# A change to a kernel

A Trainium2 kernel in raw Bass. Each change is traced through the code before it is run; then its result is given, and at the end why.

## The inputs

From the reference program:

~~~python
D_MODEL = 1024
BATCH = 1
SEQ = 512
DEPTH = 1
DEC_BATCH = 8
DEC_SEQ = 4
PAST_LEN = 4096
PAGE_SIZE = 128
N_BRANCH = 4
BRANCH_W = D_MODEL // N_BRANCH
GDN_H = 4
GDN_DK = 64
GDN_DV = BRANCH_W // GDN_H
HG_H = 4
HG_DK = 64
HG_DV = BRANCH_W // HG_H
SSD_H = 8
SSD_P = BRANCH_W // SSD_H
SSD_N = 64
SSD_G = 2
ML_H = 4
ML_DK = 64
ML_DV = BRANCH_W // ML_H
CONV_K = 4
CHUNK = 64
D_FF = -(-8 * D_MODEL // (3 * 256)) * 256
EPS = 1e-6
NEG = -1e30
GDN_CONV_W = 2 * GDN_H * GDN_DK + GDN_H * GDN_DV
SSD_CONV_W = SSD_H * SSD_P + 2 * SSD_G * SSD_N
IN_SPLITS = (GDN_CONV_W, GDN_H * GDN_DV, GDN_H, GDN_H,
             HG_H * HG_DK, HG_H * HG_DK, HG_H * HG_DV, HG_H * HG_DV,
             SSD_H * SSD_P, SSD_CONV_W, SSD_H,
             ML_H * ML_DK, ML_H * ML_DK, ML_H * ML_DV, ML_H * ML_DV, ML_H, ML_H,
             N_BRANCH * D_MODEL)
kernel_name = 'hybrid_gdn_hgrn2_ssd_mlstm_step'
~~~

The reference program's inputs, by name, type and shape:

~~~text
x_prompt: float32 [1, 512, 1024]
x_sample: float32 [8, 4, 1024]
c_prompt: float32 [1, 1024]
c_sample: float32 [8, 1024]
state_gdn: float32 [1, 8, 4, 64, 64]
state_gdn_conv: float32 [1, 8, 3, 768]
state_hgrn: float32 [1, 8, 4, 64, 64]
state_ssd: float32 [1, 8, 8, 64, 32]
state_ssd_conv: float32 [1, 8, 3, 512]
state_mlstm_c: float32 [1, 8, 4, 64, 64]
state_mlstm_n: float32 [1, 8, 4, 64]
state_mlstm_m: float32 [1, 8, 4]
ada_w: float32 [1, 1024, 6144]
ada_b: float32 [1, 6144]
norm1_w: float32 [1, 1024]
norm2_w: float32 [1, 1024]
w_in: float32 [1, 1024, 7960]
gdn_conv_w: float32 [1, 4, 768]
gdn_conv_b: float32 [1, 768]
gdn_a_log: float32 [1, 4]
gdn_dt_bias: float32 [1, 4]
gdn_norm_w: float32 [1, 64]
hg_lb_logits: float32 [1, 256]
hg_norm_w: float32 [1, 64]
ssd_conv_w: float32 [1, 4, 512]
ssd_conv_b: float32 [1, 512]
ssd_a_log: float32 [1, 8]
ssd_dt_bias: float32 [1, 8]
ssd_d: float32 [1, 8]
ssd_norm_w: float32 [1, 256]
ml_b_i: float32 [1, 4]
ml_b_f: float32 [1, 4]
ml_norm_w: float32 [1, 64]
w_branch: float32 [1, 4, 256, 1024]
w_out: float32 [1, 1024, 1024]
ffn_w_in: float32 [1, 1024, 5632]
ffn_w_out: float32 [1, 2816, 1024]
final_norm_w: float32 [1024]
~~~

## The kernel

This version passes the check below. Parts that the changes do not touch are left out, as marked.

~~~python
from contextlib import ExitStack
import numpy as np
import concourse.bass as bass
from concourse import mybir
F32 = mybir.dt.float32
F32R = mybir.dt.float32r
U32 = mybir.dt.uint32
ALU = mybir.AluOpType
ACT = mybir.ActivationFunctionType
AX = mybir.AxisListType
P = 128
D = 1024
KD = D // P
T = 512
B0, C0, SCR = 5120, 8704, 11264
NB, ND = 8, 4
NS = NB * ND
TA = T + NS
HN = TA // 2
NT = T // P
FF = 2816
KF = FF // P
DK = 64
# ... lines 24 to 33 left out
GQ, GK, GV, GZ, HQ, HF, HI, HG, SZ, SX, SB, SC, MQ, MK, MV, MO = 0, 2, 4, 6, 8, 10, 12, 14, 16, 18, 20, 21, 22, 24, 26, 28
BR = [GV, GV + 1, HI, HI + 1, SX, SX + 1, MV, MV + 1]
CONV_G, CONV_S = [0, 1, 2, 3, 4, 5], [18, 19, 20, 21]
R_G, R_S, R_M, NR, R_I, R_B = 4, 32, 64, 96, 96, 100
T_G, T_S, T_M, NCOL = 0, 4, 12, 16
# ... lines 39 to 42 left out
Z_TILES = [2 * g + c for g in Z_ORDER for c in range(2)]
LAG = 8
PIECE = KF // 2 * P
M_GATE = len(Z_TILES)
M_WOUT = M_GATE + 4 * KD
M_FFA = M_WOUT + KD
# ... lines 49 to 74 left out
class Chain:
    def __init__(self, sem, stages):
        self.sem, self.stages = sem, stages
        self.at = {(t, name): n for n, (t, name, _) in enumerate(stages)}
# ... lines 79 to 82 left out
    def after(self, eng, t, name):
        eng.wait_ge(self.sem, self.at[(t, name)] + 1)
# ... lines 85 to 210 left out
    at = {c: 0 for c in chains}
# ... lines 212 to 298 left out
def trunk(nc, A, O):
    ctx = ExitStack()
    with ctx:
        ctx.enter_context(nc.allow_non_contiguous_dma(reason="state vectors, a few KB"))
        def sb(name, shape):
            return ctx.enter_context(nc.sbuf_tensor(name, shape, F32))
        def sem(name):
            return ctx.enter_context(nc.semaphore(name))
        ps = ctx.enter_context(nc.psum_tensor("ps", [P, 8, 512], F32))
# ... lines 308 to 321 left out
        MTr = sb("MTr", [P, TA])
        kg = sb("kg", [P, 2, TA])
        S_g = sb("S_g", [P, 2, DK])
        S_h = sb("S_h", [P, 2, DK])
        S_s = sb("S_s", [P, 4, 32])
        S_cn = sb("S_cn", [P, 2, 2, DK])
        S_c, S_n = S_cn[:, 0], S_cn[:, 1]
        Q_n = sb("Q_n", [P, 2, NB])
# ... lines 330 to 332 left out
        twice = [("ring", [P, R, SLOT]),
# ... lines 334 to 336 left out
                 ("high", [P, KD, TA])]
        guards = [nc.sbuf_tensor(name, shape, F32) for name, shape in twice]
        ring, hT, pj, scr, _ = (g.__enter__() for g in guards)
        for g in reversed(guards):
            g.__exit__(None, None, None)
        ring_parts, hT_parts, pj_parts, scr_parts, h_hi = (ctx.enter_context(nc.sbuf_tensor(name + "_parts", shape, F32R)) for name, shape in twice)
# ... lines 343 to 349 left out
        Q_s, Q_g, Q_h, Q_c = (pj[:, f:f + 2, :].rearrange("k a n -> k (a n)")[:, 0:1024].rearrange("k (p b v) -> k p b v", p=2, b=NB)
# ... lines 351 to 373 left out
        h_lo = hT_parts[:, :, :]
# ... lines 375 to 382 left out
        f_hi = [pj_parts[:, i, :] for i in range(8)] + [h_hi[:, i, :] for i in range(8)] + [h_lo[:, i, :] for i in range(KF - 16)]
# ... lines 384 to 388 left out
        def piece(m):
            if m < M_GATE:
                n, e = first["z"] + m // 2, m % 2
                return n, ring[:, n % R, :].rearrange("p (k c) -> p k c", k=KD)[:, :, e * P:(e + 1) * P]
            if m < M_WOUT:
                n, e = first["gate"] + (m - M_GATE) // 2, m % 2
                return n, ring[:, n % R, :].rearrange("p (k e c) -> p k e c", k=KD, e=2)[:, :, e, :]
            if m < M_FFA:
                n, e = first["wout"] + (m - M_WOUT) // 2, m % 2
                return n, ring[:, n % R, :].rearrange("p (k c) -> p k c", k=KD)[:, :, e * P:(e + 1) * P]
            if m < M_FFB:
                n, e = first["ffa"] + (m - M_FFA) // 2, m % 2
                return n, ring[:, n % R, :].rearrange("p (k e c) -> p k e c", k=KD, e=2)[:, :, e, :]
            n = first["ffb"] + m - M_FFB
            return n, ring[:, n % R, 0:PIECE].rearrange("p (k c) -> p k c", c=P)
        def parts(m):
            n = KD if m < M_FFB else KF // 2
            return (b[m % 2][:, 0:n * P].rearrange("p (k c) -> p k c", c=P) for b in (w_hi, w_lo))
# ... lines 407 to 416 left out
        d_q = {n: sem(f"d_q_{n}") for n in ("gdn", "hgrn", "ssd", "mlstm")}
# ... lines 418 to 420 left out
        w_split_hi, w_split = sem("w_split_hi"), sem("w_split")
        w_done = sem("w_done")
        gate_read = sem("gate_read")
        act_hi, act_split = sem("act_hi"), sem("act_split")
        normed = sem("normed")
        high_done = sem("high_done")
        z_ready = sem("z_ready")
        q_out = {n: sem(f"q_out_{n}") for n in ("ssd", "gdn", "hgrn", "mlstm")}
# ... lines 429 to 437 left out
        x_done, x_read = sem("x_done"), sem("x_read")
        tile_read = sem("tile_read")
        lin_done, lin_read = sem("lin_done"), sem("lin_read")
        stored = sem("stored")
        pre_s, gdn_s, hgrn_s, rest_s, mid_s = sem("pre"), sem("gdn"), sem("hgrn"), sem("rest"), sem("mid")
# ... lines 443 to 449 left out
        hgrn = Chain(hgrn_s, [s for t in (PRE, *PAIRS) for s in hgrn_stages(t)])
        rest = Chain(rest_s, [s for t in (PRE, *tiles) for s in ssd_stages(t)] + [s for t in tiles for s in mlstm_stages(t)])
        order = shared_order({"g": gdn.stages, "h": hgrn.stages, "s": rest.stages})
        mid = [("mod2", "dve")]
        for n in range(4):
            mid += [(f"o_sq{n}", "dve"), (f"o_ss{n}", "pe"), (f"o_rs{n}", "act")]
        mid += [("up", "pe"), ("upc", "dve"), ("ss2", "pe"), ("rs2", "act"), ("ffa", "pe"), ("ffac", "dve"), ("ss3", "pe"),
                ("rs3", "act"), ("cols3", "pe"), ("colc3", "dve")]
        mid = Chain(mid_s, [(0, n, e) for n, e in mid])
        phases = [("ada1", 8), ("window", len(MIX_ORDER) + 16), ("z", len(Z_ORDER)), ("gate", 16), ("wout", 4), ("ffa", 22), ("ffb", 16)]
# ... lines 460 to 476 left out
        tiles_before = {"wout": 0, "ffa": 8, "ffb": 30}
        def landed(eng, slot, n):
            if isinstance(n, int):
# ... lines 480 to 484 left out
        def _(sp):
# ... lines 486 to 492 left out
            def load(kind, slot, idx):
# ... lines 494 to 508 left out
                elif kind == "ffa":
# ... lines 510 to 540 left out
            for at, c0, w in ((R_G, C_GA, 4), (R_S, C_DT, 8), (R_M, C_MF, 4), (R_B, C_GB, 4), (R_I, C_MI, 4)):
                sp.dma_start(wsm[:, :, at:at + w], kp("w_in")[:, :, c0:c0 + w]).then_inc(d_wsm, 16)
            for at, name, c in ((R_G, "gdn_dt_bias", 0), (R_S, "ssd_dt_bias", 0), (R_M, "ml_b_f", 0),
                                (R_G, "gdn_a_log", 1), (R_S, "ssd_a_log", 1), (R_M, "ml_b_i", 2)):
# ... lines 545 to 548 left out
            for n in range(8, len(loads)):
# ... lines 550 to 556 left out
                if n == 11:
                    pre.after(sp, 0, "xc7")
                    sp.dma_start(x_out, part(0, KD * TA)).then_inc(d_xout, 16)
                    sp.dma_start(s_hist[0:3 * NB, :], A["state_ssd_conv"][0].rearrange("b k c -> (b k) c")).then_inc(d_hist, 16)
                    pre.after(sp, 0, "norm1")
                    sp.wait_ge(d_xout, 16)
                    sp.dma_start(g_hist[0:3 * NB, :], A["state_gdn_conv"][0].rearrange("b k c -> (b k) c")).then_inc(d_hist, 16)
                if n == 14:
                    for p in range(2):
                        for q in range(2):
                            at, h = slice(q * DK, (q + 1) * DK), 2 * p + q
                            for Qx, name, d in ((Q_g, "state_gdn", "gdn"), (Q_h, "state_hgrn", "hgrn")):
                                sp.dma_start(Qx[at, p], A[name][0, :, h].rearrange("b k v -> k b v")).then_inc(d_q[d], 16)
                            sp.dma_start(Q_n[at, p, :], A["state_mlstm_n"][0, :, h].rearrange("b k -> k b")).then_inc(d_q["mlstm"], 16)
# ... lines 571 to 573 left out
            rest.after(sp, NT, "s_statec")
            for p in range(2):
                for q in range(2):
                    sp.dma_start(Q_c[q * DK:(q + 1) * DK, p], A["state_mlstm_c"][0, :, 2 * p + q].rearrange("b k v -> k b v")).then_inc(d_q["mlstm"], 16)
            stored_at = [0]
            def store(dst, src):
                sp.dma_start(dst, src).then_inc(stored, 16)
                stored_at[0] += 16
            def heads(dst, S):
                for p in range(2):
                    for q in range(2):
                        store(dst[2 * p + q], S[q * DK:(q + 1) * DK, p])
            def qheads(dst, S, name):
                for p in range(2):
                    for q in range(2):
                        sp.dma_start(dst[:, 2 * p + q].rearrange("b k v -> k b v"), S[q * DK:(q + 1) * DK, p]).then_inc(q_out[name], 16)
            def lift_weights(d):
                if d >= 2:
                    sp.wait_ge(lin_done, 4 * (d - 1))
                sp.dma_start(wb_slot[d % 2], A["w_branch"][0].rearrange("n (k p) c -> p (n k) c", p=P)[:, :, d * P:(d + 1) * P]).then_inc(d_wb[d % 2], 16)
            for g in range(2):
# ... lines 595 to 624 stand in the diff
            for idx in range(R):
                sp.wait_ge(w_split, M_GATE + 2 * (counts["gate"] - R + idx) + 2)
                load("wout", slot_of("wout", idx), idx)
                if idx % 2 == 0:
                    lift_weights(6 + idx // 2)
            for idx in range(R):
                sp.wait_ge(w_split, M_WOUT + 2 * idx + 2)
                load("ffa", slot_of("ffa", idx), idx)
            with sp.Fori(0, 4) as i:
                for r in range(R):
                    sp.wait_ge(w_split, i * (2 * R) + (M_FFA + 2 * r + 2))
                    load("ffa", slot_of("ffa", r), i * R + (R + r))
            for idx in range(5 * R, counts["ffa"]):
                sp.wait_ge(w_split, M_FFA + 2 * (idx - R) + 2)
                load("ffa", slot_of("ffa", idx), idx)
            for idx in range(R):
                sp.wait_ge(w_split, M_FFB - 2 * (R - idx) + 2)
                load("ffb", slot_of("ffb", idx), (idx % 2, idx // 2))
            with sp.Fori(0, 3) as i:
                for r in range(R):
                    sp.wait_ge(w_split, i * R + (M_FFB + r + 1))
                    load("ffb", slot_of("ffb", r), (r % 2, i * 2 + (2 + r // 2)))
            for t in range(NT + 1):
# ... lines 648 to 650 left out
                store(O[0][0, t * P:(t + 1) * P, :] if t < NT else O[1].rearrange("b t d -> (b t) d"), yt)
            sp.wait_ge(stored, stored_at[0])
            for name, n in (("ssd", 8), ("gdn", 4), ("hgrn", 4), ("mlstm", 4)):
# ... lines 654 to 657 left out
        def _(pool):
# ... lines 659 to 663 left out
            for S in (S_g, S_h, S_s):
                pool.memset(S[:, :, :], 0.0)
            pool.memset(S_cn[:, :, :, :], 0.0)
            pool.drain().then_inc(zeroed, 1)
            for chain, name, tl, po, so, d in ((gdn, "g_tailc", g_tail, O[3], O[11], d_tail_g), (rest, "s_tailc", s_tail, O[6], O[14], d_tail_s)):
                chain.after(pool, PRE, name)
                pool.dma_start(po[0, 0], tl[NS - 3:NS, :]).then_inc(d, 16)
                for b in range(NB):
                    r0 = NS + ND * b + 1
                    pool.dma_start(so[0, b], tl[r0:r0 + 3, :]).then_inc(d, 16)
        @block.tensor
        def _(pe):
# ... lines 676 to 691 left out
            pre.after(pe, 0, "ctc")
            for d in range(KD):
# ... lines 694 to 700 left out
                for h in range(2):
                    last = mm(ps[:, 4 + h, 0:HN], ones, hT[:, d, h * HN:(h + 1) * HN], d == 0, d == KD - 1)
# ... lines 703 to 710 left out
            def sum_squares(d, n):
                pe.wait_ge(squared, n + d + 1)
                for h in range(2):
                    last = mm(ps[:, 4 + h, 0:HN], ones, pair_buf[d % 2][:, h * HN:(h + 1) * HN], d == 0, d == KD - 1)
                last.then_inc(summed, 1)
            def three(out, wh, wl, hi, lo, start, stop):
                mm(out, wh, hi, start, False)
                mm(out, wl, hi, False, False)
                return mm(out, wh, lo, False, stop)
            def unit_part(u, part_):
# ... lines 721 to 724 left out
                if kind == "mix":
# ... lines 726 to 728 left out
                    wh, (_, wl) = mix_hi(e), mix_weights(v, e)
                    for k in range(4 * e, 4 * e + 4):
                        if v == 0 and h == 0:
                            pe.wait_ge(h_split, k + 2)
                        c = slice(h * HN, (h + 1) * HN)
                        last = three(ps[:, bank, 0:HN], wh[:, k % 4, :], wl[:, k % 4, :], h_hi[:, k, c], h_lo[:, k, c], k == 0, k == KD - 1)
# ... lines 735 to 752 left out
            def half(q):
                return slice(q * DK, (q + 1) * DK)
            def block(t, j, b):
                return slice((t + j) * P + b * DK, (t + j) * P + (b + 1) * DK)
# ... lines 757 to 762 left out
            def q_products(bank, col, Qt, qs):
                for p in range(2):
                    for b in range(NB):
                        for q in range(2):
                            at = col + p * NS + ND * b
                            last = mm(ps[half(q), bank + q, at:at + ND], Qt[half(q), p, b, :], qs[half(q), p, ND * b:ND * b + ND],
                                      False, p == 1 and b == NB - 1)
                return last
            def gdn_pe():
# ... lines 772 to 776 left out
                for n in range(4):
                    gdn.begin(pe, PRE, f"g_l2_{n}")
                    for h in range(2):
                        last = mm(ps[:, 4 + h, 0:HN], b64, part(544 * n, TA)[:, h * HN:(h + 1) * HN])
# ... lines 781 to 783 left out
                for t in PAIRS[:-1]:
                    c = slice(t * P, (t + 2) * P)
# ... lines 786 to 790 left out
                    if t == 0:
                        rest.after(pe, PRE, "s_rcolc2")
                    for j in range(2):
                        for p in range(2):
                            at = slice(j * 256 + p * P, j * 256 + (p + 1) * P)
# ... lines 796 to 850 left out
                c = slice(T, TA)
# ... lines 852 to 922 left out
                outputs(t, 4, lambda h: g_u[0:w, h * DK:(h + 1) * DK], D_, S_g, Q_g, qs, 0).then_inc(gdn_s, 1)
# ... lines 924 to 1038 left out
            def hgrn_pe():
# ... lines 1040 to 1045 left out
                for t in PAIRS[:-1]:
# ... lines 1047 to 1080 left out
                    for n, S in enumerate((S_h, S_h1, S_h2, S_h3)):
                        j, b = n // 2, n % 2
                        for p in range(2):
                            for q in range(2):
                                col = j * P + p * DK
                                last = mm(ps[half(q), 6 + b, col:col + DK], S[half(q), p, :], f(hQ)[half(q), p, block(0, j, b)], False, j == 1 and p == 1)
# ... lines 1087 to 1089 left out
                c = slice(T, TA)
# ... lines 1091 to 1106 left out
                outputs(t, 6, lambda h: hV[0:w, h * DK:(h + 1) * DK], hD[0:w, 0:4 * w].rearrange("m (h l) -> m h l", h=4),
                        S_h, Q_h, f(hQ), 0).then_inc(hgrn_s, 1)
# ... lines 1109 to 1112 left out
            def rest_pe():
                rest.begin(pe, PRE, "s_w")
                pe.wait_ge(h_split, KD + 1)
                for h in range(2):
                    c = slice(h * HN, (h + 1) * HN)
                    for k in range(KD):
                        last = three(ps[:, 2 + h, 0:HN], wsm_hi[:, k, :], wsm_lo[:, k, :], h_hi[:, k, c], h_lo[:, k, c], k == 0, k == KD - 1)
# ... lines 1120 to 1134 left out
                for t in range(NT + 1):
                    w = P if t < NT else NS
                    c = slice(t * P, t * P + w)
                    l = DK if t < NT else NS
                    tok = lambda r: slice(t * P + r.start, t * P + r.stop)
# ... lines 1140 to 1162 left out
                    if t < NT:
# ... lines 1164 to 1179 left out
                        for b, S in enumerate((S_s, S_s1)):
                            for j in range(4):
                                for g in range(2):
                                    last = mm(ps[32 * j:32 * j + 32, 2 + g, 384 + b * DK:384 + (b + 1) * DK], S[half(g), j, :],
# ... lines 1184 to 1193 left out
                    for b in range(NB):
                        for j in range(4):
                            for g in range(2):
                                last = mm(ps[32 * j:32 * j + 32, 2 + g, ND * b:ND * b + ND], Qs(Q_s)[half(g), j, b, :],
                                          qs[half(g), j, ND * b:ND * b + ND], False, b == NB - 1)
# ... lines 1199 to 1208 left out
                for t in range(NT + 1):
                    w = P if t < NT else NS
                    c = slice(t * P, t * P + w)
# ... lines 1212 to 1219 left out
                    for p in range(2):
                        last = bcast2(ps[:, 3, p * w:(p + 1) * w], R_M + 2 * p, 1, Er[0:NR, c])
# ... lines 1222 to 1225 left out
                    for q in range(2):
                        for p in range(2):
                            for r in blocks_of(t):
                                last = mm(ps[r, 2, (2 * q + p) * l:(2 * q + p + 1) * l], pick(R_M + 2 * p + q, l),
# ... lines 1230 to 1235 left out
                    if t < NT:
# ... lines 1237 to 1240 left out
                        state_outputs(2, (S_c, S_cn1[:, 0]), f(bQ))
                        state_outputs(2, (S_n, S_cn1[:, 1]), f(bQ), P).then_inc(rest_s, 1)
                        yield
                    else:
                        rest.begin(pe, t, "m_out")
                        pe.wait_ge(d_q["mlstm"], 128)
                        vals = lambda h: bV[0:w, h * DK:(h + 1) * DK]
                        on = lambda h: ones[0:w, 0:DK]
                        outputs(t, 2, vals, v(bD), S_c, Q_c, f(bQ), 0)
                        outputs(t, 2, on, v(bD), S_n, Q_n[:, :, :].unsqueeze(3).to_broadcast([P, 2, NB, DK]), f(bQ), 256).then_inc(rest_s, 1)
                        yield
                    rest.begin(pe, t, "m_den")
                    for p in range(2):
                        last = bcast2(ps[:, 2, p * w:(p + 1) * w], R_M + 2 * p, 1, Vr[0:NR, c])
# ... lines 1255 to 1272 left out
            def product(m, bank, hi, lo, start=True, stop=True, at=None, tiles_split=None, tiles=act_split):
                pe.wait_ge(w_split, (m if at is None else at) + 1)
                wh, wl = parts(m)
                n = len(hi)
                for k in range(n):
                    if tiles_split is not None:
                        pe.wait_ge(tiles, tiles_split + k + 1)
                    for h in range(2):
                        c = slice(h * HN, (h + 1) * HN)
                        o = ps[:, bank + h, 0:HN]
                        mm(o, wh[:, k, :], hi[k][:, c], start and k == 0, False)
                        mm(o, wl[:, k, :], hi[k][:, c], False, False)
                        last = mm(o, wh[:, k, :], lo[k][:, c], False, stop and k == n - 1)
                last.then_inc(w_done, 1)
            h_parts = [h_hi[:, k, :] for k in range(KD)], [h_lo[:, k, :] for k in range(KD)]
            for k in range(M_WOUT + LAG):
                if k < M_WOUT:
                    if k >= 2:
                        pe.wait_ge(gate_read, k - 1)
                    product(k, 2 * (k % 2), *h_parts)
                if 2 <= k < 6:
                    n = k - 2
                    mid.begin(pe, 0, f"o_ss{n}")
                    for f in range(2):
                        for h in range(2):
                            last = mm(ps[:, 4 + 2 * f + h, 0:HN], ones if n == 2 else b64, rms[n][f][:, h * HN:(h + 1) * HN])
                    last.then_inc(mid_s, 1)
                if k >= M_GATE + LAG:
                    j = k - M_GATE - LAG
# ... lines 1302 to 1306 left out
                    if j >= 2:
                        pe.wait_ge(lin_read, j - 1)
                    for h in range(2):
                        for kk in range(2):
                            last = mm(ps[:, 4 + 2 * (j % 2) + h, 0:HN], wb_slot[d % 2][:, 2 * n + kk, :],
                                      pj[:, BR[2 * n + kk], h * HN:(h + 1) * HN], kk == 0, kk == 1)
                    last.then_inc(lin_done, 1)
            pe.drain().then_inc(mid_s, 1)
            mid.begin(pe, 0, "ss2")
            for j in range(KD):
                if j >= 2:
                    pe.wait_ge(tile_read, tiles_before["wout"] + j - 1)
                product(M_WOUT + j, 2 * (j % 2), m_hi, m_lo, tiles_split=0 if j == 0 else None)
                if j:
                    sum_squares(j - 1, 0)
            sum_squares(KD - 1, 0)
            pe.drain().then_inc(mid_s, 1)
            mid.begin(pe, 0, "ffa")
            pe.wait_ge(act_split, KD + 1)
            def ffa(idx, par):
# ... lines 1327 to 1339 stand in the diff
            pe.drain().then_inc(mid_s, 1)
            def ffb(d, par, kind):
                if kind == "later":
                    pe.wait_ge(tile_read, d + (tiles_before["ffb"] - 1))
                for e in range(2):
# ... lines 1345 to 1352 stand in the diff
            for d in range(2, KD):
                ffb(d, d % 2, "later")
                sum_squares(d - 1, KD)
            def turn(t, bank, k0=0):
                w = P if t < NT else NS
                for k in range(k0, KD):
                    if t == 0:
                        pe.wait_ge(y_ready, k + 1)
                    last = tr(ps[0:w, bank + k // 4, (k % 4) * P:(k % 4 + 1) * P], xT[:, k, t * P:t * P + w])
                last.then_inc(y_done, 1)
            turn(0, Y_BANK[0])
            sum_squares(KD - 1, KD)
            pe.drain().then_inc(mid_s, 1)
            pe.wait_ge(tile_read, tiles_before["ffb"] + KD)
            turn(1, Y_BANK[1])
            turn(2, Y_BANK[2])
            mid.begin(pe, 0, "cols3")
            for t in range(NT + 1):
                w = P if t < NT else NS
                last = mm(ps[0:w, 4, t:t + 1], rstd[0:1, t * P:t * P + w], ones[0:1, 0:1])
# ... lines 1373 to 1378 left out
        def _(act):
# ... lines 1380 to 1402 left out
            rsqrt(pre, "rs1", two(rstd[:, :]), ps[:, 4:6, 0:HN], 1.0 / D)
# ... lines 1404 to 1416 left out
            act.activation(h_hi[:, :, T:TA], hT[:, :, T:TA], ACT.Copy).then_inc(h_split_hi, 1)
            for k in range(KD):
                act.wait_ge(normed, k + 2)
                act.activation(h_hi[:, k, 0:T], hT[:, k, 0:T], ACT.Identity, bias=mod[:, k, 0:1]).then_inc(h_split_hi, 1)
            act.drain().then_inc(pre_s, 1)
            def read_group(g):
# ... lines 1423 to 1425 left out
                if kind == "mix":
# ... lines 1427 to 1429 left out
                    act.activation(pj[:, f, h * HN:(h + 1) * HN], ps[:, h, 0:HN], ACT.Copy).then_inc(x_read, 1)
# ... lines 1431 to 1435 left out
            def gdn_act():
# ... lines 1437 to 1440 left out
                for n in range(4):
                    gdn.begin(act, PRE, f"g_l2r{n}")
                    x = part(2176 + 544 * n, TA)
                    act.activation(two(x), ps[:, 4:6, 0:HN], ACT.Ln, bias=colp[:, 3:4])
# ... lines 1445 to 1468 left out
            def hgrn_act():
# ... lines 1470 to 1477 left out
                rest.after(act, PRE, "s_w")
                for m in range(2):
                    act.activation(kg[:, m, :], pj[:, HF + m, :], ACT.Sigmoid, scale=-1.0)
# ... lines 1481 to 1505 left out
            def rest_act():
# ... lines 1507 to 1513 left out
                act.activation(two(Vr[0:32, :]), ps[R_I:P, 2:4, 0:HN], ACT.Sigmoid)
# ... lines 1515 to 1525 left out
                act.activation(Vr[R_M:NR, :], MTr[R_M:NR, :], ACT.Exp, scale=-1.0)
# ... lines 1527 to 1546 left out
            def high(m, at=None, n_at=None):
                n, src = piece(m)
                landed(act, n % R, n if n_at is None else n_at)
                if m >= 2:
                    act.wait_ge(w_done, (m if at is None else at) + (-1))
                hi, _ = parts(m)
                act.activation(hi, src, ACT.Copy).then_inc(w_split_hi, 1)
            rest.after(act, NT, "m_normc")
            high(0)
            hgrn.after(act, NT, "h_statec")
            high(1)
            def z_out(m):
                act.wait_ge(w_done, m + 1)
                act.wait_ge(q_out[("gdn", "hgrn")[m // 2]], 64)
                act.activation(two(pj[:, Z_TILES[m], :]), ps[:, 2 * (m % 2):2 * (m % 2) + 2, 0:HN], ACT.Copy).then_inc(gate_read, 1)
            def gate_out(k):
                act.wait_ge(w_done, M_GATE + k + 1)
                if k >= len(gates):
                    act.wait_ge(lin_read, k - len(gates) + 1)
                act.activation(two(gates[k % len(gates)]), ps[:, 2 * (k % 2):2 * (k % 2) + 2, 0:HN], ACT.Sigmoid).then_inc(gate_read, 1)
            def merged_high(d):
                act.wait_ge(merged, d + 1)
# ... lines 1569 to 1574 stand in the diff
                if m < M_GATE:
                    z_out(m)
                else:
                    gate_out(m - M_GATE)
                if n >= 0:
                    mid.begin(act, 0, f"o_rs{n}")
                    for f in range(2):
                        act.activation(two(rms[n][f]), ps[:, 4 + 2 * f:6 + 2 * f, 0:HN], ACT.Ln,
                                       scale=1.0 / (P if n == 2 else DK), bias=colp[:, 3:4])
                    act.drain().then_inc(mid_s, 1)
                    for f in range(2):
# ... lines 1586 to 1596 stand in the diff
                    act.wait_ge(branch_ready, 1)
                high(M_GATE + k + 2)
                gate_out(k)
                if k >= LAG + 4 and (k - LAG) % 4 == 0 and k < 4 * KD - 3:
                    merged_high((k - LAG) // 4 - 1)
            for d in range((4 * KD - 4 - LAG) // 4, 6):
                merged_high(d)
            act.wait_ge(lin_done, 4 * KD - 3)
            merged_high(6)
            merged_high(7)
            for j in range(KD):
                high(M_WOUT + j + 2)
            rsqrt(mid, "rs2", two(rstd[:, :]), ps[:, 4:6, 0:HN], 1.0 / D)
            act.wait_ge(normed, KD + 2)
            act.activation(h_hi[:, :, T:TA], hT[:, :, T:TA], ACT.Copy).then_inc(high_done, 1)
            for k in range(KD):
                act.wait_ge(normed, KD + k + 3)
                act.activation(h_hi[:, k, 0:T], hT[:, k, 0:T], ACT.Identity, bias=mod[:, 24 + k, 0:1]).then_inc(high_done, 1)
            def ff_act(i, r, last=False):
                e = r % 2
                m = M_FFA + 2 * ((r + 1) % R) if not last else M_FFB
                for q in range(2):
                    at = i * 2 + (M_FFA + 2 + q)
                    high(m + q, at=at, n_at=i + (first["ffa"] + 1) if not last else None)
                    if q == 0:
                        act.wait_ge(w_done, i * 2 + (M_FFA + 1))
                        act.wait_ge(lin_read, i + (4 * KD - 1))
                        act.activation(two(pair_buf[e][:, :]), ps[:, 2 * e:2 * e + 2, 0:HN], ACT.Silu).then_inc(tile_read, 1)
# ... lines 1625 to 1631 left out
            mid.after(act, 0, "ffac")
            for k in range(8, KF):
                act.activation(f_hi[k], pj[:, 8 + k, :], ACT.Copy).then_inc(act_hi, 1)
            with act.Fori(0, 3) as i:
                for r in range(R):
                    high(M_FFB + (2 + r) % R, at=i * R + (M_FFB + 2 + r), n_at=i * R + (first["ffb"] + 2 + r))
            for q in range(2):
                high(M_FFB + 14 + q)
            rsqrt(mid, "rs3", two(rstd[:, :]), ps[:, 4:6, 0:HN], 1.0 / D)
            mid.after(act, 0, "colc3")
# ... lines 1642 to 1646 left out
        def _(dve):
# ... lines 1648 to 1668 left out
            for b in (MTr, Vr):
# ... lines 1670 to 1679 left out
            def ada_bias(c0, c1):
                return vt[:, V_ADAB + c0:V_ADAB + c1].unsqueeze(2).to_broadcast([P, c1 - c0, 9])
# ... lines 1682 to 1689 left out
            def coefficients(w0, c0):
                ts(coef[:, :, :], mod[:, c0 + KD:c0 + 2 * KD, :], 1.0, None, ADD)
                tt(coef[:, :, :], coef[:, :, :], vt[:, w0:w0 + KD].unsqueeze(2).to_broadcast([P, KD, 9]), MUL)
            def normalise_samples(x, c0):
                hs = hT[:, :, T:TA]
                h4 = hs.rearrange("p k (b t) -> p k b t", t=ND)
                tt(hs, x[:, :, T:TA], rstd[:, T:TA].unsqueeze(1).to_broadcast([P, KD, NS]), MUL)
                for b in range(NB):
                    c = slice(ND * b, ND * b + ND)
                    dve.tensor_tensor(hs[:, :, c], hs[:, :, c], coef[:, :, 1 + b:2 + b].to_broadcast([P, KD, ND]), MUL)
                dve.drain()
                for b in range(NB):
                    c = slice(ND * b, ND * b + ND)
                    dve.tensor_tensor(hs[:, :, c], hs[:, :, c], mod[:, c0:c0 + KD, 1 + b:2 + b].to_broadcast([P, KD, ND]), ADD)
# ... lines 1704 to 1715 left out
            dve.tensor_tensor(h_lo[:, :, T:TA], hT[:, :, T:TA], h_hi[:, :, T:TA].bitcast(F32), SUB).then_inc(h_split, 1)
            for k in range(KD):
# ... lines 1718 to 1720 left out
                dve.scalar_tensor_tensor(out=h_lo[:, k, 0:T], in0=hT[:, k, 0:T], scalar=mod[:, k, 0:1],
                                         in1=h_hi[:, k, 0:T].bitcast(F32), op0=ADD, op1=SUB).then_inc(h_split, 1)
            def tail_copies(feats, bank, tl, spad):
# ... lines 1724 to 1729 left out
                for m, f in enumerate(feats):
                    dve.tensor_copy(sp7[:, m, :, 3:7], pj[:, f, T:TA].rearrange("p (b t) -> p b t", t=ND))
            def conv(f, acc, hist7, w_, b_):
                sa = acc[:, T:TA].rearrange("p (b t) -> p b t", t=ND)
# ... lines 1734 to 1763 left out
            def rest_pre():
# ... lines 1765 to 1771 left out
                ts(two(z), ps[0:NR, 2:4, 0:HN], colp[0:NR, 0:1], cst[0:NR, K_SGN:K_SGN + 1], ADD, MUL)
# ... lines 1773 to 1790 left out
                m4 = slice(R_M, R_M + 4)
                iv = t2
                cp(two(iv[R_M:NR, :]), ps[R_I:P, 2:4, 0:HN])
                ts(iv[R_M:NR, :], iv[R_M:NR, :], colp[R_M:NR, 2:3], None, ADD)
                dve.tensor_tensor_scan(MTr[m4, 0:T], t1[m4, 0:T], iv[m4, 0:T], 0.0, ADD, ALU.max)
# ... lines 1796 to 1798 left out
                cp(isq[:, :, 1:5], iv[m4, T:TA].rearrange("p (b t) -> p b t", t=ND))
                dve.memset(fsq, -BIG)
                dve.drain()
                cp(fsq[:, :, 1:5], t1[m4, T:TA].rearrange("p (b t) -> p b t", t=ND))
# ... lines 1803 to 1806 left out
                cp(MTr[m4, T:TA].rearrange("p (b t) -> p b t", t=ND), osq.rearrange("p (b t) -> p b t", t=5)[:, :, 1:5])
                dve.tensor_copy(mp[m4, DK:T].rearrange("p (n l) -> p n l", l=DK),
                                MTr[m4, DK - 1:T - 1:DK].unsqueeze(2).to_broadcast([4, T // DK - 1, DK]))
                dve.tensor_copy(mp[m4, T:TA].rearrange("p (b t) -> p b t", t=ND), isq[:, :, 0:1].to_broadcast([4, NB, ND]))
# ... lines 1811 to 1815 left out
                tt(Rr[m4, :], Rr[m4, :], MTr[m4, :], SUB)
                tt(Er[0:NR, :], Rr[0:NR, :], mp, ADD)
                for c0, n, l in ((0, T // DK, DK), (T, NB, ND)):
# ... lines 1819 to 1823 left out
                ts(Vr[R_M:NR, :], Vr[R_M:NR, :], 1e38, None, ALU.min)
# ... lines 1825 to 1827 left out
                for n in range(3):
                    rest.begin(dve, PRE, f"s_rcolc{n}")
                    for t in range(2 * n, min(2 * n + 2, NT + 1)):
                        w = P if t < NT else NS
                        for r0, c0, m in ((R_G, T_G, 4), (R_S, T_S, 8), (R_M, T_M, 4)):
# ... lines 1833 to 1845 left out
            def hgrn_pre():
# ... lines 1847 to 1851 left out
                rest.after(dve, PRE, "s_w")
                dve.tensor_copy(hrow2[0:1, 0:256].rearrange("o (h v) -> o h v", v=32), hrow[0:1, 256:264].unsqueeze(2).to_broadcast([1, 8, 32]))
# ... lines 1854 to 1896 left out
            def decays(t, w, D, bank, row, chain):
# ... lines 1898 to 1903 left out
                dve.tensor_tensor(D4, D4, neg(t).unsqueeze(1).to_broadcast([w, 4, l]), ADD).then_inc(chain.sem, 1)
# ... lines 1905 to 1922 left out
            def gdn_dve():
                yield from gdn_pre()
                for t in PAIRS[:-1]:
# ... lines 1926 to 1951 left out
                    dve.tensor_tensor(D_, D_, neg(t).unsqueeze(1).to_broadcast([P, 8, DK]), ADD).then_inc(gdn_s, 1)
# ... lines 1953 to 2036 left out
            def gdn_prompt_dve(t):
                heads = lambda x: x.rearrange("m (p q v) -> m q p v", p=2, q=2)
                for j in range(2):
                    c = slice((t + j) * P, (t + j + 1) * P)
                    for b in range(2):
                        r = half(b)
                        gdn.begin(dve, t, f"g_uc{j}{b}")
                        dve.tensor_tensor(heads(g_ub[b][r, :]), ps[r, 4:6, 0:P].rearrange("m q (p v) -> m q p v", p=2),
                                          heads(g_w[r, j * 256:(j + 1) * 256]), ADD)
# ... lines 2046 to 2049 left out
                        grow(S_g[:, :, :], eG[:, :, e:e + 1].to_broadcast([P, 2, DK]),
# ... lines 2051 to 2060 left out
            def hgrn_dve():
                yield from hgrn_pre()
                for t in PAIRS:
                    w, m, l, a = (2 * P, P, DK, 4) if t < NT else (NS, NS, NS, 2)
                    c = slice(t * P, t * P + w)
                    f = lambda b: b[:, 0:2 * w].rearrange("k (p l) -> k p l", p=2)
                    heads = lambda b: b[0:m, 0:2 * a * l].rearrange("m (q a l) -> m q a l", q=2, a=a)
                    score = ps[0:m, 6:8, 0:a * l].rearrange("m q (a l) -> m q a l", a=a)
                    every = lambda x: x.unsqueeze(1).unsqueeze(1).to_broadcast([m, 2, a, l])
                    g = pj[:, HF:HF + 2, c]
                    E_ = f(hEf)
                    def level_diff(n):
                        s = LEVELS[n]
                        x, e = (b.rearrange("k p (b i) -> k p b i", i=2 * s) for b in (g, E_))
                        mid = x[:, :, :, s - 1:s].to_broadcast([P, 2, w // (2 * s), s])
                        dve.tensor_tensor(e[:, :, :, 0:s], mid, x[:, :, :, 0:s], SUB)
                        dve.tensor_tensor(e[:, :, :, s:2 * s], x[:, :, :, s:2 * s], mid, SUB)
                    hgrn.begin(dve, t, "h_diag")
                    dve.tensor_tensor(heads(hD), score, every(in_block(K_ID64, t)), MUL)
# ... lines 2080 to 2082 left out
                    for n in levels_of(t):
# ... lines 2084 to 2092 left out
                        dve.copy_predicated(heads(hD), every(in_block(K_M64 + n * DK, t).bitcast(U32)), score)
                        if n != levels_of(t)[-1]:
                            level_diff(n + 1)
                        else:
                            i = DK if t < NT else ND
# ... lines 2098 to 2118 left out
                    if t < NT:
                        states = (S_h, S_h1, S_h2, S_h3, S_h)
# ... lines 2121 to 2127 left out
                        carry(S_h, S_h3, eH, 3)
# ... lines 2129 to 2140 left out
                    hgrn.begin(dve, t, "h_statec")
                    grow(Q_h[:, :, :, :], eH[:, :, :].unsqueeze(3).to_broadcast([P, 2, NB, DK]),
# ... lines 2143 to 2145 left out
            def rest_dve():
                yield from rest_pre()
                for t in range(NT + 1):
                    w = P if t < NT else NS
                    c = slice(t * P, t * P + w)
# ... lines 2151 to 2156 left out
                    heads = lambda kind, n: col(t, kind, T_S, 8, w, n).rearrange("m (g j) l -> m g j l", g=2)
                    dve.tensor_tensor(D24, ps[0:w, 2:4, 0:4 * l].rearrange("m g (j l) -> m g j l", j=4), heads(0, l), SUB)
                    dve.drain()
                    dve.tensor_tensor(D8, D8, neg(t).unsqueeze(1).to_broadcast([w, 8, l]), ADD)
# ... lines 2161 to 2163 left out
                    dve.tensor_tensor(D24, D24, ps[0:w, 2:4, 0:l].unsqueeze(2).to_broadcast([w, 2, 4, l]), MUL)
                    dve.tensor_tensor(bKd[0:w, :].rearrange("m (g j n) -> m g j n", g=2, j=4),
                                      ps[0:w, 2, 128:256].rearrange("m (g n) -> m g n", g=2).unsqueeze(2).to_broadcast([w, 2, 4, DK]),
                                      heads(1, DK), MUL)
# ... lines 2168 to 2174 left out
                    dve.tensor_tensor(bQ[:, 0:4 * w].rearrange("k (j l) -> k j l", j=4), E4,
                                      pj[:, SC, c].unsqueeze(1).to_broadcast([P, 4, w]), MUL)
# ... lines 2177 to 2182 left out
                    if t < NT:
                        for b, (S, S_next) in enumerate(((S_s, S_s1), (S_s1, S_s))):
                            rest.begin(dve, t, f"s_outc{b}")
                            tt(S_next[:, :, :], S[:, :, :], eR[:, :, b:b + 1].to_broadcast([P, 4, 32]), MUL)
# ... lines 2187 to 2207 left out
                    for j in range(4):
                        grow(Qs(Q_s)[:, j], eR[:, j, :].unsqueeze(2).to_broadcast([P, NB, 32]),
# ... lines 2210 to 2212 left out
                for t in range(NT + 1):
                    w = P if t < NT else NS
                    c = slice(t * P, t * P + w)
# ... lines 2216 to 2240 left out
                    if t < NT:
                        for b, (S, S_next) in enumerate(((S_cn, S_cn1), (S_cn1, S_cn))):
                            rest.begin(dve, t, f"m_outc{b}")
                            for p in range(2):
                                dve.scalar_tensor_tensor(out=S_next[:, :, p, :], in0=S[:, :, p, :], scalar=eR[:, p, b:b + 1],
# ... lines 2246 to 2270 left out
                    if t == NT:
                        rest.begin(dve, t, "m_statec")
                        grow(Q_c[:, :, :, :], eR[:, 0:2, :].unsqueeze(3).to_broadcast([P, 2, NB, DK]),
# ... lines 2274 to 2276 left out
                        rest.begin(dve, t, "m_normc")
                        grow(Q_n[:, :, :], eR[:, 0:2, :], ps[:, 2, 0:2 * NB].rearrange("k (p b) -> k p b", p=2), None, rest)
# ... lines 2279 to 2286 left out
            mid.begin(dve, 0, "mod2")
            gdn.after(dve, NT, "g_statec")
            hgrn.after(dve, NT, "h_statec")
            rest.after(dve, NT, "m_normc")
            dve.wait_ge(x_read, GROUPS)
            tt(mod[:, 16:48, :], mod[:, 16:48, :], ada_bias(16, 48), ADD)
            done(mid)
            def low(m, at=None):
                _, src = piece(m)
                hi, lo = parts(m)
                dve.wait_ge(w_split_hi, (m if at is None else at) + 1)
                dve.tensor_tensor(lo, src, hi.bitcast(F32), SUB).then_inc(w_split, 1)
            for m in range(3):
                low(m)
            for n in range(4):
                gate_t = (GZ, HG, SZ, MO)[n]
                mid.begin(dve, 0, f"o_sq{n}")
                if n == 2:
                    dve.wait_ge(z_ready, 2)
                for f in range(2):
                    o = pj[:, BR[2 * n + f], :]
                    if n == 2:
                        tt(o, o, pj[:, gate_t + f, :], MUL)
                    dve.tensor_tensor(rms[n][f], o, o, MUL)
                done(mid)
                low(n + 3)
            for n in range(4):
                gate_t = (GZ, HG, SZ, MO)[n]
                dve.wait_ge(rms_ready, n + 1)
                for f in range(2):
                    o = pj[:, BR[2 * n + f], :]
                    wn = (V_GN, V_HN, V_SN + f, V_MN)[n]
                    stt(o, o, vt[:, wn:wn + 1], rms[n][f], MUL, MUL)
                low(n + 7)
# ... lines 2321 to 2327 stand in the diff
                dve.drain().then_inc(branch_ready, 1)
            low(11)
            low(12)
            def merged_low(d):
                dve.wait_ge(act_hi, d + 1)
                dve.tensor_tensor(m_lo[d], merged_t(pj, d), m_hi[d].bitcast(F32), SUB).then_inc(act_split, 1)
            for k in range(4 * KD):
                if M_GATE + k + LAG + 1 < M_WOUT + 2:
                    low(M_GATE + k + LAG + 1)
                dve.wait_ge(lin_done, k + 1)
                dve.wait_ge(gate_read, M_GATE + k + 1)
                lift = ps[:, 4 + 2 * (k % 2):6 + 2 * (k % 2), 0:HN]
                gate_t = two(gates[k % len(gates)])
                out = merged_t(pj, k // 4)
                if k % 4 == 0:
                    dve.tensor_tensor(two(out), gate_t, lift, MUL).then_inc(lin_read, 1)
                    dve.drain()
                else:
                    dve.tensor_tensor(two(Rr[:, :]), gate_t, lift, MUL).then_inc(lin_read, 1)
                    dve.drain()
# ... lines 2348 to 2353 left out
            mid.begin(dve, 0, "upc")
            done(mid)
# ... lines 2356 to 2358 left out
            def residual(pieces, d, c0):
                par = d % 2
                dve.wait_ge(w_done, pieces)
                gt = mod[:, c0 + d, :]
                n1 = T - HN
                dve.scalar_tensor_tensor(out=xT[:, d, 0:HN], in0=ps[:, 2 * par, 0:HN], scalar=gt[:, 0:1], in1=xT[:, d, 0:HN], op0=MUL, op1=ADD)
                dve.scalar_tensor_tensor(out=xT[:, d, HN:T], in0=ps[:, 2 * par + 1, 0:n1], scalar=gt[:, 0:1], in1=xT[:, d, HN:T], op0=MUL, op1=ADD)
                m = Rr[:, 0:NS].rearrange("p (b t) -> p b t", t=ND)
                tt(m, ps[:, 2 * par + 1, n1:HN].rearrange("p (b t) -> p b t", t=ND), gt[:, 1:9].unsqueeze(2).to_broadcast([P, NB, ND]), MUL)
                dve.tensor_tensor(xT[:, d, T:TA], xT[:, d, T:TA], Rr[:, 0:NS], ADD)
                dve.drain().then_inc(tile_read, 1)
# ... lines 2370 to 2378 left out
            mid.after(dve, 0, "rs2")
# ... lines 2380 to 2383 left out
            dve.tensor_tensor(h_lo[:, :, T:TA], hT[:, :, T:TA], h_hi[:, :, T:TA].bitcast(F32), SUB).then_inc(act_split, 1)
            for k in range(KD):
# ... lines 2386 to 2388 left out
                dve.scalar_tensor_tensor(out=h_lo[:, k, 0:T], in0=hT[:, k, 0:T], scalar=mod[:, 24 + k, 0:1],
                                         in1=h_hi[:, k, 0:T].bitcast(F32), op0=ADD, op1=SUB).then_inc(act_split, 1)
            def ff_dve(i, r, last=False):
                e = r % 2
                m = M_FFA + 2 * ((r + 1) % R) if not last else M_FFB
                low(m, at=i * 2 + (M_FFA + 2))
                low(m + 1, at=i * 2 + (M_FFA + 3))
                dve.wait_ge(tile_read, i + (tiles_before["ffa"] + 1))
                dve.wait_ge(w_done, i * 2 + (M_FFA + 2))
                out = pj[:, 8 + i, :] if isinstance(i, int) else pj[:, bass.ds(i + 8, 1), :].rearrange("p o n -> p (o n)")
                dve.tensor_tensor(two(out), two(pair_buf[e][:, :]), ps[:, 4 + 2 * e:6 + 2 * e, 0:HN], MUL).then_inc(lin_read, 1)
# ... lines 2400 to 2402 left out
            def ff_low(k):
                dve.wait_ge(act_hi, KD + k + 1)
                dve.tensor_tensor(f_lo[k], pj[:, 8 + k, :], f_hi[k].bitcast(F32), SUB).then_inc(act_split, 1)
# ... lines 2406 to 2409 left out
            mid.begin(dve, 0, "ffac")
            done(mid)
# ... lines 2412 to 2421 left out
            mid.begin(dve, 0, "colc3")
# ... lines 2423 to 2425 left out
            done(mid)
# ... lines 2427 to 2458 left out
_OUTS = [(1, T, D), (NB, ND, D)] + _state_shapes(1) + _state_shapes(NB)
# ... lines 2460 to 2472 left out
~~~

## The check

Each version is built for the chip and then run in the instruction-level simulator with its race detector on. The run must end, and the outputs must be finite and agree with the reference within bounds. A version can fail by a data race, a semaphore race, a deadlock, NaN or inf, wrong values, a read of memory that it has not written, or a refusal by the build. The simulator fills memory that was never written with NaN and refuses most reads of bytes that still belong to an earlier tile. The race detector takes semaphore waits and drains, with what follows from them, as order. Queue order serves between TensorE's matmuls and transposes, except in the row-tile case below; on another engine it does not order a compute instruction's write after an earlier compute instruction's read, whatever the distance. It also counts as data races, when nothing orders them, two engines on one PSUM bank and 32-partition quadrant, reads included; two matmuls from different row tiles of one tiling mode into one bank and quadrant; and two Pool instructions in which different Q7 cores both read or both write the same 16 partitions, the cores being counted from each operand's start partition. A wait on an engine's compute instruction covers its earlier compute instructions. Most reads of SBUF or PSUM bytes last written under another tensor's name are refused, padding included.

## Change 1, to the kernel above

~~~diff
--- before.py
+++ after.py
@@ -595,30 +595,32 @@
                 for j in range(4):
                     sp.dma_start(O[13][0, :, 4 * g + j].rearrange("b n v -> n b v"), Qs(Q_s)[g * DK:(g + 1) * DK, j]).then_inc(q_out["ssd"], 16)
                     store(O[5][0, 0, 4 * g + j], S_s[g * DK:(g + 1) * DK, j])
-            hgrn.after(sp, NT, "h_statec")
-            lift_weights(0)
-            qheads(O[12][0], Q_h, "hgrn")
-            heads(O[4][0, 0], S_h)
             gdn.after(sp, NT, "g_statec")
             qheads(O[10][0], Q_g, "gdn")
-            heads(O[2][0, 0], S_g)
-            rest.after(sp, NT, "m_normc")
-            lift_weights(1)
-            qheads(O[15][0], Q_c, "mlstm")
-            heads(O[7][0, 0], S_c)
-            for p in range(2):
-                for q in range(2):
-                    store(O[16][0, :, 2 * p + q].rearrange("b k -> k b"), Q_n[q * DK:(q + 1) * DK, p, :])
-                    store(O[8][0, 0, 2 * p + q].unsqueeze(1), S_n[q * DK:(q + 1) * DK, p, 0:1])
-            store(O[9][0].rearrange("o h -> h o"), MTr[R_M:R_M + 4, T - 1:T])
-            store(O[17][0].rearrange("b h -> h b"), MTr[R_M:R_M + 4, T + ND - 1:TA:ND])
+            hgrn.after(sp, NT, "h_statec")
+            qheads(O[12][0], Q_h, "hgrn")
             for idx in range(counts["gate"]):
                 if idx < 2:
                     sp.wait_ge(x_done, TILE_DONE[EARLY + 2 * idx + 1])
                 else:
                     sp.wait_ge(w_split, 2 * idx - 2)
                 load("gate", slot_of("gate", idx), idx)
+                if idx == 1:
+                    lift_weights(0)
+                    rest.after(sp, NT, "m_normc")
+                    lift_weights(1)
+                    qheads(O[15][0], Q_c, "mlstm")
+                if idx in (2, 3, 4):
+                    out, S = ((4, S_h), (2, S_g), (7, S_c))[idx - 2]
+                    heads(O[out][0, 0], S)
+                if idx in (5, 6):
+                    p = idx - 5
+                    for q in range(2):
+                        store(O[16][0, :, 2 * p + q].rearrange("b k -> k b"), Q_n[q * DK:(q + 1) * DK, p, :])
+                        store(O[8][0, 0, 2 * p + q].unsqueeze(1), S_n[q * DK:(q + 1) * DK, p, 0:1])
                 if idx == 7:
+                    store(O[9][0].rearrange("o h -> h o"), MTr[R_M:R_M + 4, T - 1:T])
+                    store(O[17][0].rearrange("b h -> h b"), MTr[R_M:R_M + 4, T + ND - 1:TA:ND])
                     sp.dma_start(part(0, KD * TA), x_out).then_inc(d_xin, 16)
                 if idx >= 8 and idx % 2 == 0:
                     lift_weights(idx // 2 - 2)
@@ -1327,13 +1329,21 @@
                 later = not isinstance(idx, int) or idx >= 2
                 if later:
                     pe.wait_ge(tile_read, idx + (tiles_before["ffa"] - 1))
-                product(M_FFA, 2 * par, *h_parts, at=idx * 2 + M_FFA,
-                        tiles_split=KD + 1 if isinstance(idx, int) and idx == 0 else None)
+                product(M_FFA, 2 * par, *h_parts, at=idx * 2 + M_FFA)
                 if later:
                     pe.wait_ge(lin_read, idx + (4 * KD - 1))
                 product(M_FFA + 1, 4 + 2 * par, *h_parts, at=idx * 2 + (M_FFA + 1))
-            for idx in range(2):
-                ffa(idx, idx)
+            pe.wait_ge(w_split, M_FFA + 2)
+            for k in range(KD):
+                pe.wait_ge(act_split, KD + 2 + k)
+                for e in range(2):
+                    wh, wl = parts(M_FFA + e)
+                    for h in range(2):
+                        c = slice(h * HN, (h + 1) * HN)
+                        last = three(ps[:, 4 * e + h, 0:HN], wh[:, k, :], wl[:, k, :], h_hi[:, k, c], h_lo[:, k, c], k == 0, k == KD - 1)
+                    if k == KD - 1:
+                        last.then_inc(w_done, 1)
+            ffa(1, 1)
             with pe.Fori(0, KF // 2 - 1) as i:
                 for r in range(2):
                     ffa(i * 2 + (2 + r), r)
@@ -1345,8 +1355,8 @@
                     c = slice(11 * e, 11 * e + 11)
                     product(M_FFB + e, 2 * par, f_hi[c], f_lo[c], e == 0, e == 1, at=d * 2 + (M_FFB + e),
                             tiles_split=2 * KD + 1 + 11 * e if kind == "first" else None)
-            mid.after(pe, 0, "ffac")
             for d in range(2):
+                pe.wait_ge(tile_read, tiles_before["ffb"] + (d - 1))
                 ffb(d, d, "first" if d == 0 else "second")
                 if d:
                     sum_squares(d - 1, KD)
@@ -1569,6 +1579,9 @@
                 act.activation(m_hi[d], merged_t(pj, d), ACT.Copy).then_inc(act_hi, 1)
             for z in (SZ, SZ + 1):
                 act.activation(pj[:, z, :], pj[:, z, :], ACT.Silu).then_inc(z_ready, 1)
+            act.drain()
+            for z in (MO, MO + 1):
+                act.activation(pj[:, z, :], pj[:, z, :], ACT.Sigmoid).then_inc(z_ready, 1)
             for m in range(M_GATE + 2):
                 n = m - 2
                 high(m + 2)
@@ -1586,11 +1599,11 @@
                         act.activation(rms[n][f], rms[n][f], ACT.Exp, scale=-0.5)
                     act.drain().then_inc(rms_ready, 1)
             act.drain()
+            high(M_GATE + 4)
+            gate_out(2)
             for z in (GZ, GZ + 1, HG, HG + 1):
                 act.activation(pj[:, z, :], pj[:, z, :], ACT.Silu).then_inc(z_ready, 1)
-            for z in (MO, MO + 1):
-                act.activation(pj[:, z, :], pj[:, z, :], ACT.Sigmoid).then_inc(z_ready, 1)
-            for k in range(2, 4 * KD):
+            for k in range(3, 4 * KD):
                 if k == GBUF.index(SB):
                     act.wait_ge(q_out["mlstm"], 64)
                 if k == len(GBUF):
@@ -2321,7 +2334,7 @@
             for n in range(4):
                 gate_t = (GZ, HG, SZ, MO)[n]
                 if n != 2:
-                    dve.wait_ge(z_ready, (4, 6, 2, 8)[n])
+                    dve.wait_ge(z_ready, (6, 8, 2, 4)[n])
                     for f in range(2):
                         o = pj[:, BR[2 * n + f], :]
                         tt(o, o, pj[:, gate_t + f, :], MUL)
~~~

### Trace

1. Hunks in order.
 - SP: state stores reordered. `gdn.after` now precedes `hgrn.after`. Gate loads 0 and 1 move ahead of `rest.after(sp, NT, "m_normc")`. `lift_weights(0)`, `lift_weights(1)` and `qheads(..., "mlstm")` move to idx 1, and the S, Q_n and MTr stores to idx 2 to 7.
 - PE ffa: tile 0 is written out by hand, both halves interleaved over k, banks 0, 1 and 4, 5.
 - PE ffb: `mid.after(pe, 0, "ffac")` becomes a `tile_read` wait per d.
 - ACT: the MO sigmoids move to follow the SZ silus, behind a drain.
 - ACT: `high(M_GATE + 4)` and `gate_out(2)` move ahead of the GZ/HG silus; the k loop starts at 3.
 - DVE: `z_ready` thresholds become (6, 8, 2, 4).

2. SP, sources of the moved stores. S_h follows `hgrn.after`, S_g follows `gdn.after`, and S_c, S_n, Q_n and MTr follow `rest.after`, all earlier on SP. Each source is therefore final at issue. Could a later writer reach them now? In the old order too, these stores signalled only `stored`, and the printed wait on it is `sp.wait_ge(stored, stored_at[0])` at the end. Issuing early never ordered a later overwrite after completion. S_g, S_h and S_cn are tensors of their own, and no printed line writes them afterwards. The total is unchanged: four heads per state, four Q_n, four S_n, two MTr.

3. SP, gate loads 0 and 1 without m_normc. They wait for `x_done` at `TILE_DONE[EARLY + 1]` and `[EARLY + 3]`, that is, for PE having consumed window tiles. PE consumes split weights only after the splitters have read the ring slot, so this wait covers the slot's readers and its earlier landing. The TILE_DONE table and slot map are left out. Idx 2 waits for `w_split` 2, the first z load's two pieces, as before.

4. SP, cycles. Does ACT or PE need something now behind a later SP wait? `z_out` needs q_out of gdn and hgrn at 64, and both are issued before any gate load. The mlstm q_out and both lifts are issued at idx 1, ahead of the first `w_split` wait. The m_normc chain does not use gate weights in any printed line. Idx 7 waits for `w_split` 12 and idx 2 for 2, as before. No cycle appears.

5. PE ffa tile 0. M_GATE = 4, since z_out indexes two groups by m // 2, so M_WOUT = 36 and M_FFA = 44. The wait is `w_split` 46, hence low(45), hence high(45), which waits for `w_done` 44, all wout products. That does not need tile 0. The DVE line for low(45) is left out, but ff_dve begins at piece 46, so low(45) is independent of ffa 0.

6. act_split counts: merged_low gives 8, the sample part gives 9, the eight k parts end at 17. The new waits are 10 + k: 10 at k=0, 14 at k=4, 17 at k=7. The old `tiles_split=KD+1` gave KD+1+k+1, the same values. Banks `4 * e + h` are 0, 1, 4, 5, equal to `2 * par` and `4 + 2 * par` for par 0. Four groups are open at once, but in four different banks. The Trainium skill's page on PSUM limits what `first_mm` clears to one 2 KiB bank and the quadrants written, so none clears another. Each starts at k=0 on its first matmul and stops at k=7.

7. Previous readers of those banks: 4 and 5 held ss2, read by ACT's rs2, and `mid.begin(pe, 0, "ffa")` follows rs2. Banks 0 and 1 were read by DVE's residual for wout tile 6, before the DVE increments awaited here. `w_done` rises to 45 after half e=0 at k=7 and 46 after e=1. high(46) waits for 45 and overwrites b[0], whose last read is that e=0 matmul; high(47) waits for 46 and takes b[1]. `ffa(1, 1)` then uses banks 2, 3, 6, 7 and waits for `w_split` 47 and 48.

8. PE ffb. `tile_read` is 8 from wout plus 22 silus. d=0 waits for 29, the silu of ffa tile 20, last reader of banks 0 and 1. d=1 waits for 30, the silu of tile 21 in banks 2 and 3. d=2 waits for 31, the first residual. The parity matches.

9. What else did the ffac wait cover? Operands: d=0 waits for `act_split` 18 through 39, ff_low(0) to ff_low(21). Each follows its act_hi, so every f_hi and f_lo element is written first. Banks 4 and 5, next written by `sum_squares(0, KD)`, were last read by DVE before ff_low(21), whose increment PE needed for 39. Chain order: ACT's `mid.after(act, 0, "ffac")` precedes f_hi[8..], so `act_split` 39 follows the ffac increment, and PE's ss3 increment cannot arrive before it.

10. ACT MO sigmoids. Is raw MO complete? ACT copies the mix tiles into pj, and the new `act.drain()` stands before the in-place sigmoid. Does anything need raw MO later? o_sq uses the gate tile only for n == 2, and DVE's n=3 multiplication wants the sigmoid. The rms buffers and gates 0 and 1 were already written while MO was live, so they are not MO.

11. z_ready order: SZ gives 1, 2; MO 3, 4; GZ 5, 6; HG 7, 8. DVE waits for GZ 6, HG 8, MO 4, and SZ's 2 stands. Each threshold matches its increment.

12. ACT gate 2. `high(8)` waits for `w_done` 7. Product 6 needs `gate_read` 5 (given by gate 0) and low(6), which is issued in the o_sq loop. `gate_out(2)` waits for `w_done` 7 also. No piece is skipped: k=3 does high(9). Does skipping k=2 lose a conditional wait? Only if `GBUF.index(SB)` or `len(GBUF)` is 2; GBUF is left out, so this stays unproved. Nor is it shown that GBUF[2] differs from GZ or HG, though gates over those tiles would need `branch_ready`, awaited at `len(GBUF)`. The GZ/HG silus still follow the drain placed after z_out.

13. Weighing. No printed line leads to a fault; the semaphore sums agree throughout. The riskiest new access is ffb's first write to banks 0 and 1 and its reads without ffac, closed by `tile_read` 29 and the `act_split` waits. Residual risk lies in the omitted GBUF and in the earlier ring loads. The forecast is a pass.

Verdict before the run: it passes the check (chance of passing: 85 in 100).

### Result

The version passed the check. It also gave the right result on a Trainium2 chip.

## Why change 1 passed

A near version failed with a data race:

~~~text
RaceCondition: Single-core race (core 0)
READ(pj) without proper synchronization with prior op WRITE(pj) which is Activation instruction #248, but this READ is only synchronized with Activation instructions through #247.
Prior Instruction I-9309 : ACT Activation wait:S[x_done]>=67 out=[dt.float32@pj_set+15776:[[16320, 128], [1, 272]]] in=[dt.float32@ps_set:[[4096, 128], [1, 272]], 0, 1, 0] func=ActivationFunctionType.Copy  update:S[x_read]++1
Current Instruction I-9321 : ACT Activation out=[dt.float32@pj_set+15776:[[16320, 128], [1, 544]]] in=[dt.float32@pj_set+15776:[[16320, 128], [1, 544]], 0, 1, 0] func=ActivationFunctionType.Sigmoid  update:S[z_ready]++1
~~~

From that version to this one:

~~~diff
--- before.py
+++ after.py
@@ -1580,4 +1580,5 @@
             for z in (SZ, SZ + 1):
                 act.activation(pj[:, z, :], pj[:, z, :], ACT.Silu).then_inc(z_ready, 1)
+            act.drain()
             for z in (MO, MO + 1):
                 act.activation(pj[:, z, :], pj[:, z, :], ACT.Sigmoid).then_inc(z_ready, 1)
~~~

The easiest place to break is the moved MO sigmoid. It reads and rewrites `pj[:, z, :]`, which ACT's own window copies filled, and ACT queue order alone does not cover the read. The line that keeps it right is the new `act.drain()` between the SZ silus and `for z in (MO, MO + 1)`.

The near version lacks only that line. Its message names the pair: I-9309, a Copy of 272 columns to `pj_set+15776`, and I-9321, the Sigmoid over 544 columns at the same offset. 15776 is 29 × 544, so the tile is MO + 1. The read was synchronised with Activation instructions only through #247, and the copy is #248.

Before the change the MO sigmoids stood after the later `act.drain()` that follows the z loop, which covered these copies. Moving them above it removed that cover.

The deciding rule, a completion order between an ACT write and a later ACT read, comes from the message and the checker's text. The Trainium skill's VectorE page supports it: it reports a stale ScalarE accumulator output read as the next operand's `scale`. It does not measure this Copy and Sigmoid pair, and the near version on a chip is not run.

The thresholds `(6, 8, 2, 4)` match the new order of `z_ready` increments.

The trace in hindsight. Step 10 decided it: it asked whether raw MO was complete and closed that with the new `act.drain()`, the line whose absence makes the near version race. Recounted: `act_split` 10 to 17 and 18 to 39, `tile_read` 29, 30, 31, `w_split` 46 to 48, `w_done` 44 and 7, `z_ready` 2, 4, 6, 8.

Steps 3, 5 and 12 rested on left-out lines: TILE_DONE and the slot map, the DVE line for low(45), and GBUF. The pass settles these doubts for the checker, and the correct chip output agrees. Step 2 tested later writers for S_g, S_h and S_cn only, leaving Q_n and MTr unexamined; the pass covers them too.

To carry over. When an in-place ScalarE activation is moved above a drain, check that a wait or another drain still covers the same engine's earlier writes to that tile, and recount every threshold on the semaphore whose increments changed order.
